# A change to a kernel

A Trainium2 kernel in raw Bass. Each change is traced through the code before it is run; then its result is given, and at the end why.

## The inputs

From the reference program:

~~~python
D_MODEL = 1024
BATCH = 1
SEQ = 1024
DEPTH = 2
N_A_LAYERS = DEPTH // 2
N_B_LAYERS = DEPTH - N_A_LAYERS
CHUNK = 128
SGU_WIDTH = D_MODEL
SGU_GROUPS = 8
SGU_GROUP_DIM = SGU_WIDTH // SGU_GROUPS
HEAD_DIM = 64
N_Q_HEADS = D_MODEL // HEAD_DIM
N_KV_HEADS = 4
Q_PER_KV = N_Q_HEADS // N_KV_HEADS
WINDOW = 128
BLOCK = WINDOW
D_FF = ((8 * D_MODEL // 3 + 255) // 256) * 256
CONV_WIDTH = 3
EPS = 1e-6
kernel_name = "yoco_gmlp_swa_sink_convffn"
_drawn_inputs = setup_inputs
def setup_inputs(seed: int = 0) -> dict:
    key = jax.random.key(seed)
    ks = jax.random.split(key, 20)
    def nrm(k, shape, scale):
        return jax.random.normal(k, shape, jnp.float32) * scale
    def gain(k, shape):
        return 1.0 + 0.1 * jax.random.normal(k, shape, jnp.float32)
    qd = N_Q_HEADS * HEAD_DIM
    return {
        "x": nrm(ks[0], (BATCH, SEQ, D_MODEL), 1.0),
        "a_norm": gain(ks[1], (N_A_LAYERS, D_MODEL)),
        "a_w_in": nrm(ks[2], (N_A_LAYERS, D_MODEL, 2 * SGU_WIDTH), D_MODEL ** -0.5),
        "a_v_norm": gain(ks[3], (N_A_LAYERS, SGU_WIDTH)),
        "a_w_s": nrm(ks[4], (N_A_LAYERS, SGU_GROUPS, CHUNK, CHUNK), CHUNK ** -0.5),
        "a_b_s": gain(ks[5], (N_A_LAYERS, SGU_GROUPS, CHUNK)),
        "a_w_out": nrm(ks[6], (N_A_LAYERS, SGU_WIDTH, D_MODEL), SGU_WIDTH ** -0.5),
        "f_norm": gain(ks[7], (DEPTH, D_MODEL)),
        "f_w_in": nrm(ks[8], (DEPTH, D_MODEL, 2 * D_FF), D_MODEL ** -0.5),
        "f_conv_w": nrm(ks[9], (DEPTH, CONV_WIDTH, 2 * D_FF), CONV_WIDTH ** -0.5),
        "f_conv_b": nrm(ks[10], (DEPTH, 2 * D_FF), 0.02),
        "f_w_out": nrm(ks[11], (DEPTH, D_FF, D_MODEL), D_FF ** -0.5),
        "kv_norm": gain(ks[12], (D_MODEL,)),
        "w_kv": nrm(ks[13], (D_MODEL, 2 * N_KV_HEADS * HEAD_DIM), D_MODEL ** -0.5),
        "k_norm": gain(ks[14], (HEAD_DIM,)),
        "b_norm": gain(ks[15], (N_B_LAYERS, D_MODEL)),
        "b_w_q": nrm(ks[16], (N_B_LAYERS, D_MODEL, qd), D_MODEL ** -0.5),
        "b_q_norm": gain(ks[17], (N_B_LAYERS, HEAD_DIM)),
        "b_sinks": nrm(ks[18], (N_B_LAYERS, N_Q_HEADS), 1.0),
        "b_w_o": nrm(ks[19], (N_B_LAYERS, qd, D_MODEL), qd ** -0.5),
    }
def setup_inputs(seed=0):
    import zlib
    import numpy as np
    out = dict(_drawn_inputs(seed))
    spreads = {}
    factors = {'f_conv_b': 3.245, 'k_norm': 3.597, 'b_norm': 3.514, 'b_q_norm': 3.514, 'b_sinks': 8.0}
    for name, (base, spread) in spreads.items():
        noise = np.random.default_rng([zlib.crc32(name.encode()), seed]).standard_normal(out[name].shape)
        drawn = base * np.exp(spread * noise) if base else spread * noise
        out[name] = __import__('jax').numpy.asarray(drawn.astype(out[name].dtype))
    for name, factor in factors.items():
        out[name] = (out[name] * factor).astype(out[name].dtype)
    return out
~~~

## The kernel

This version passes the check below. Parts that the changes do not touch are left out, as marked.

~~~python
from contextlib import ExitStack
import concourse.bass as bass
from concourse import mybir
P = 128
D = 1024
T = 1024
KT = D // P
NCH = T // P
HALF = T // 2
HD = 64
NKV = 4
QPK = 4
# ... lines 13 to 44 left out
def step_outs(n):
    o = (2 * n + 4) % (2 * KT)
    return [(o // KT, o % KT), (o // KT, o % KT + 1)]
class Count:
    def __init__(self, start=0):
        self.start, self.n, self.i, self.stride, self.first = start, 0, None, 0, 0
# ... lines 51 to 53 left out
    def now(self, off=0):
        v = self.start + self.n + off
        return v if self.i is None else self.i * self.stride + v
    def some(self):
        return self.i is not None or self.start + self.n > 0
    def enter(self, i, stride, first=0):
        self.start, self.n = self.start + self.n - first * stride, 0
        self.i, self.stride, self.first = i, stride, first
    def leave(self, trips):
        assert self.n == self.stride, (self.n, self.stride)
        self.start += self.stride * (trips + self.first)
        self.n, self.i = 0, None
def build(nc, x_t, w_av, w_au, w_ao, w_f_in, w_f_out, w_kv, w_q, w_o, w_s, b_s, params, out_t):
    ctx = ExitStack()
    with ctx:
# ... lines 69 to 79 left out
        small = sb("small", [P, 8, 32], F32)
# ... lines 81 to 87 left out
        v_sb = sb("v_sb", [P, NCH, D], F32, region)
        wst = sb("wst", [P, 8, 2, P], F32R, region)
        bs_bc = sb("bs_bc", [P, 8, P], F32, region)
        vn_hi = sb("vn_hi", [P, NCH, P], F32R, region)
        vn_lo = sb("vn_lo", [P, NCH, P], F32R, region)
# ... lines 93 to 103 left out
        q_sb = sb("q_sb", [P, NKV, NCH, QPK * HD], F32, region)
        k_sb = sb("k_sb", [P, NCH, NKV * HD], F32, region)
        vv_sb = sb("vv_sb", [P, NCH, NKV * HD], F32, region)
# ... lines 107 to 111 left out
        kdup = sb("kdup", [P, NCH, 2, HD], F32, part)
        kT_hi = sb("kT_hi", [P, T], F32R, part)
        kT_lo = sb("kT_lo", [P, T], F32R, part)
        vd_hi = sb("vd_hi", [P, NCH, 2, HD], F32R, part)
        vd_lo = sb("vd_lo", [P, NCH, 2, HD], F32R, part)
# ... lines 117 to 194 left out
        qT_done = sem("qT_done")
        lg_full = sem("lg_full")
        lg_done = sem("lg_done")
# ... lines 198 to 201 left out
        pT_full = sem("pT_full")
# ... lines 203 to 212 left out
        def _(sp):
# ... lines 214 to 229 left out
            def looped(first, trips, body, strides):
                with sp.Fori(first, first + trips) as i:
                    for c, st in zip(use, strides):
                        c.enter(i, st, first)
# ... lines 234 to 276 left out
        def _(pool):
# ... lines 278 to 329 left out
            blk = Count()
            def probabilities(n):
                b0 = 1 if n == 0 else 0
                pool.wait_ge(den_done, blk.add())
                p = lg[:, n % 2, :, b0:2, :].rearrange("p h b s -> p h (b s)")
                nc.gpsimd.tensor_tensor(p, p, small[:, 4 + n % 2, 16:20].unsqueeze(2)
                                        .broadcast_to([P, QPK, P * (2 - b0)]), ALU.mult).then_inc(p_done, 1)
            with pool.Fori(0, NKV) as j:
                blk.enter(j, NCH)
                for n in range(NCH):
                    probabilities(n)
                blk.leave(NKV)
            h_odd(h_hi_f, h_lo_f)
        @block.scalar
        def _(act):
# ... lines 345 to 357 left out
            def root(norm, half):
                c = slice(4 * half, 4 * half + 4)
                act.wait_ge(rec_done, 2 * norm + half + 1)
                nc.scalar.activation(small[:, 2, c], small[:, 3, c], ACT.Sqrt).then_inc(root_done, 1)
# ... lines 362 to 383 left out
            def loop(first, trips, counts, body):
                with act.Fori(first, first + trips) as i:
                    for c, st in counts:
                        c.enter(i, st, first)
# ... lines 388 to 413 left out
            nc.scalar.activation(small[:, 2, 0:NCH], small[:, 3, 0:NCH], ACT.Sqrt).then_inc(vr_root, 1)
# ... lines 415 to 517 left out
                                    (silus, 2), (hi_n, 2), (out_blocks, 4)], body)
                act.wait_ge(out_full[3], out_blocks.now())
                split(s1)
                up_tap(0, PAIRS - 1)
                split(s2)
                product_upper(0)
                up_tap(1, PAIRS - 1)
                product_upper(1)
                out_blocks.add(4)
            ffn(0)
            def f_ready(half, k):
                act.wait_ge(out_free[k % 4], OUTS_F // 4 - 4 + 2 * half + k // 4 + 1)
            def kv_late():
                act.wait_ge(out_full[3], OUTS_F // 4)
                split_scaled(1)
            norm_halves(2, h_hi_b, f_ready, lambda: split_scaled(0), kv_late)
            heads = Count()
            def head_squares(s):
                if heads.some():
                    act.wait_ge(hms_done, heads.now())
                nc.scalar.activation(nrm[:, 0:2, :].rearrange("p a n -> p (a n)"), flat(4 * s, 4),
                                     ACT.Square).then_inc(hsq_done, 1)
            def head_root():
                act.wait_ge(hms_done, heads.add())
                nc.scalar.activation(small[:, 2, :], small[:, 3, :], ACT.Sqrt).then_inc(hroot, 1)
            split_pair(0, split_scaled)
            head_squares(0)
            head_root()
            split_pair(1, split_scaled)
            nc.scalar.activation(vv_sb[:, :, :].rearrange("p n c -> p (n c)"), flat(4, 4),
                                 ACT.Copy).then_inc(cols_free[1], 1)
            def q_body(i):
                for s in range(2):
                    split_pair(s, split_scaled)
                    head_squares(s)
                    head_root()
            loop(0, 2, [(use[0], 2), (use[1], 2), (cols[0], 1), (cols[1], 1), (heads, 2), (halves, 2)], q_body)
            blk = Count()
            grp = Count()
            o_outs = Count(OUTS_F // 4)
            act.wait_ge(cols_free[0], 1 + COLS_ALL)
            act.wait_ge(cols_free[1], 1 + COLS_ALL)
            act.wait_ge(gain_ready, 1)
            def q_upper(j, n):
                nc.scalar.activation(q2[:, :, 0, :],
                                     q_sb[:, bass.ds(j, 1), n, :].rearrange("p a (h d) -> p (a h) d", d=HD),
                                     ACT.Copy).then_inc(q2_hi_done, 1)
            def q_copy(off):
                act.wait_ge(qT_full, blk.now(off))
                nc.scalar.activation(qT[:, :, :].rearrange("p h t -> p (h t)"), flat(6, 1),
                                     ACT.Copy).then_inc(qT_done, 1)
            def p_upper(m):
                st = slice(1 if m == 0 else 0, 2)
                act.wait_ge(pT_full, blk.now(-1))
                nc.scalar.activation(pT_hi[:, st, :], banks[:, 2 + st.start:4, :],
                                     ACT.Copy).then_inc(pT_hi_done, 1)
            def o_upper(m):
                act.wait_ge(o_full, blk.now(-1))
                o_ps = banks[:, 7, :].rearrange("p (m e t) -> p m e t", m=2, e=2)
                for e in range(2):
                    last = nc.scalar.activation(o_hi[e * HD:(e + 1) * HD, :, m * P:(m + 1) * P],
                                                o_ps[e * HD:(e + 1) * HD, :, e, :], ACT.Copy)
                last.then_inc(o_hi_done, 1)
            def v_upper(j, part):
                t = slice(4 * part, 4 * part + 4)
                nc.scalar.activation(vd_hi[:, t, :, :], twice(vv_sb[:, t, bass.ds(j * HD, HD)]),
                                     ACT.Copy).then_inc(vd_hi_done, 1)
            def core(j, first):
                nc.scalar.activation(kdup[:, :, :, :], twice(k_sb[:, :, bass.ds(j * HD, HD)]),
                                     ACT.Copy).then_inc(kdup_done, 1)
                q_upper(j, 0)
                if not first:
                    p_upper(6)
                act.wait_ge(kT_full, grp.add())
                nc.scalar.activation(kT_hi[:, :], flat(0, 2), ACT.Copy,
                                     scale=small[:, 5, 0:1]).then_inc(kT_hi_done, 1)
                q_copy(1)
                v_upper(j, 0)
                q_upper(j, 1)
                if not first:
# ... lines 598 to 616 stand in the diff
                    if not first:
                        if n < 6:
                            o_outs.add()
                        if n == 4:
                            act.wait_ge(out_full[1], o_outs.now(-1))
                            split(0)
                        if n == 6:
                            act.wait_ge(out_full[1], o_outs.now())
                            split(1)
                    if n >= 6:
                        o_outs.add()
                    blk.add()
            core(0, True)
            loop(1, NKV - 1, [(use[0], 1), (use[1], 1), (blk, NCH), (grp, 1), (o_outs, NCH)],
                 lambda j: core(j, False))
            p_upper(6)
            o_upper(6)
            blk.add()
            p_upper(7)
            o_upper(7)
            def b_ready(half, k):
                act.wait_ge(out_free[k % 2], BANKS_B[0] - KT + 4 * half + k // 2 + 1)
            def f_late():
                act.wait_ge(out_full[1], BANKS_B[1] - 2)
                split(0)
            norm_halves(3, h_hi_f, b_ready, lambda: split(2), f_late)
            ffn(1)
        @block.vector
        def _(dve):
            use = [Count() for _ in range(RING)]
            steps = Count()
            def link(ins):
                ins.then_inc(dve_step, 1)
                dve.wait_ge(dve_step, steps.add())
            def split(slot):
                dve.wait_ge(w_hi_done[slot], use[slot].add())
                nc.vector.tensor_tensor(w_lo[:, slot, :], w_raw[:, slot, :], w_hi[:, slot, :].bitcast(F32),
                                        ALU.subtract).then_inc(w_ready[slot], 1)
            def refine(r, root, mean, tmp):
                link(nc.vector.tensor_tensor(tmp, root, root, ALU.mult))
                link(nc.vector.scalar_tensor_tensor(out=tmp, in0=tmp, scalar=-0.5, in1=mean,
                                                    op0=ALU.mult, op1=ALU.mult))
                link(nc.vector.scalar_tensor_tensor(out=r, in0=tmp, scalar=1.5, in1=root,
                                                    op0=ALU.add, op1=ALU.mult))
            def add_square(norm, half, k):
                j = 7 * half + k - 1
                dve.wait_ge(sq_done, 16 * norm + 8 * half + k + 1)
                if j:
                    dve.wait_ge(sq_added, ADDED[norm] + j)
                nc.vector.tensor_tensor(acc[:, half, :], acc[:, half, :], sqs[:, j % 2, :],
                                        ALU.add).then_inc(sq_added, 1)
            def mean_square(norm, half):
                c = slice(4 * half, 4 * half + 4)
                dve.wait_ge(ms_full, 2 * norm + half + 1)
                link(nc.vector.tensor_scalar(small[:, 1, c], banks[:, R_BANK[half], 0:4], 1.0 / D, EPS,
                                             ALU.mult, ALU.add))
                nc.vector.reciprocal(small[:, 3, c], small[:, 1, c]).then_inc(rec_done, 1)
            def diagonals(norm, half):
                c = slice(4 * half, 4 * half + 4)
                dve.wait_ge(root_done, 2 * norm + half + 1)
                refine(small[:, 2, c], small[:, 2, c], small[:, 1, c], small[:, 3, c])
                nc.vector.tensor_tensor(acc[:, half, :].rearrange("p (b t) -> p b t", t=P),
                                        ident[:, :].unsqueeze(1).broadcast_to([P, 4, P]),
                                        small[:, 2, c].unsqueeze(2).broadcast_to([P, 4, P]),
                                        ALU.mult).then_inc(diag_done, 1)
            def h_scaled(norm, half, k, gain):
                if k == 0:
                    dve.wait_ge(r_full, 2 * norm + half + 1)
                t = 8 * half + k
                if t >= 2:
                    dve.wait_ge(h_ready[k % 2], 8 * norm + t // 2)
                x, r = xT[:, k, half * HALF:(half + 1) * HALF], banks[:, R_BANK[half], :]
                if gain is None:
                    nc.vector.tensor_tensor(h_f[:, k % 2, :], r, x, ALU.mult).then_inc(h_f32, 1)
                else:
                    nc.vector.scalar_tensor_tensor(out=h_f[:, k % 2, :], in0=x,
                                                   scalar=par[:, gain + k:gain + k + 1], in1=r,
                                                   op0=ALU.mult, op1=ALU.mult).then_inc(h_f32, 1)
            def h_lower(norm, half, k, h_hi, h_lo):
# ... lines 696 to 730 left out
            def loop(first, trips, counts, body):
                with dve.Fori(first, first + trips) as i:
                    for c, st in counts:
                        c.enter(i, st, first)
# ... lines 735 to 756 left out
            def v_body(i):
                for s in range(2):
# ... lines 759 to 764 left out
                    link(nc.vector.tensor_reduce(small[:, 0, bass.ds(cb * NCH, NCH)], v_sq, AX_X, ALU.add))
            loop(0, 2, [(use[0], 2), (use[1], 2), (cols[0], 1), (cols[1], 1), (steps, 4)], v_body)
            link(nc.vector.tensor_reduce(small[:, 1, 0:NCH], small[:, 0, :].rearrange("p (c n) -> p n c", n=NCH),
                                         AX_X, ALU.add))
            link(nc.vector.tensor_scalar(small[:, 1, 0:NCH], small[:, 1, 0:NCH], 1.0 / D, EPS, ALU.mult, ALU.add))
            nc.vector.reciprocal(small[:, 3, 0:NCH], small[:, 1, 0:NCH]).then_inc(vr_rec, 1)
            dve.wait_ge(vr_root, 1)
            refine(small[:, 2, 0:NCH], small[:, 2, 0:NCH], small[:, 1, 0:NCH], small[:, 3, 0:NCH])
            g_n = Count()
            dve.wait_ge(bs_landed, 16)
            def normalised(g, n):
                vf = nrm[:, 0, :].rearrange("p (n c) -> p n c", c=P)
                nc.vector.tensor_tensor(vf, v_sb[:, :, bass.ds(g * P, P)],
                                        small[:, 2, 0:NCH].unsqueeze(2).broadcast_to([P, NCH, P]),
# ... lines 779 to 782 left out
            def mixed(g, s):
# ... lines 784 to 790 left out
                link(nc.vector.tensor_tensor(m, m, bs_bc[:, bass.ds(g, 1), :].broadcast_to([P, NCH, P]), ALU.add))
# ... lines 792 to 870 left out
                    product(0, i - 1)
                    split(s2)
                    product_lower(0)
                    product(1, i - 1)
                    split(s0)
                    product_lower(1)
                    gate_taps(0, i)
                    split(s1)
                    gate_taps(1, i)
                    split(s2)
                    add_pair_outs(0)
                    split(s0)
                    add_pair_outs(1)
                loop(1, PAIRS - 1, [(use[0], 2), (use[1], 2), (use[2], 2), (tap_n[0], 2), (tap_n[1], 2),
                                    (hi_n, 2), (lo_n, 2), (steps, 4)] + [(c, 4) for c in outs], body)
                split(s1)
                product(0, PAIRS - 1)
                split(s2)
                product_lower(0)
                product(1, PAIRS - 1)
                product_lower(1)
            ffn(0)
            norm_halves(2, h_hi_b, h_lo_b, None, lambda dt: add_out(dt % 4, dt, 0),
                        lambda dt: add_out(dt % 4, dt, 1), lambda: split(0), lambda: split(1))
            heads = Count()
            def head_norm(s, dst):
                n = heads.add()
                dve.wait_ge(hsq_done, n)
                link(nc.vector.tensor_reduce(small[:, 1, :],
                                             nrm[:, 0:2, :].rearrange("p a (h d) -> p (a h) d", d=HD),
                                             AX_X, ALU.add))
                link(nc.vector.tensor_scalar(small[:, 1, :], small[:, 1, :], 1.0 / HD, EPS, ALU.mult, ALU.add))
                nc.vector.reciprocal(small[:, 3, :], small[:, 1, :]).then_inc(hms_done, 1)
                dve.wait_ge(hroot, n)
                refine(small[:, 2, :], small[:, 2, :], small[:, 1, :], small[:, 3, :])
                nc.vector.tensor_tensor(dst, flat(4 * s, 4).rearrange("p (h d) -> p h d", d=HD),
                                        small[:, 2, :].unsqueeze(2).broadcast_to([P, NCH * QPK, HD]),
                                        ALU.mult).then_inc(cols_free[s], 1)
            split(0)
            split(1)
            head_norm(0, k_sb[:, :, :].rearrange("p n (h d) -> p (n h) d", d=HD))
            split(0)
            split(1)
            def q_body(i):
                for s in range(2):
                    split(0)
                    split(1)
                    head_norm(s, q_sb[:, bass.ds(i * 2 + s, 1), :, :]
                              .rearrange("p a n (h d) -> p (a n h) d", d=HD))
            loop(0, 2, [(use[0], 2), (use[1], 2), (heads, 2), (steps, 10)], q_body)
            nc.vector.scalar_tensor_tensor(out=small[:, 5, 0:1], in0=par[:, COL_QG:COL_QG + 1],
                                           scalar=float(HD) ** -0.5, in1=par[:, COL_KG:COL_KG + 1],
                                           op0=ALU.mult, op1=ALU.mult).then_inc(gain_ready, 1)
            dve.wait_ge(gain_ready, 1)
            dve.wait_ge(consts_done, 7)
            blk, grp = Count(), Count()
            sinks = small[:, 5, 4:8]
            top, negm, sink_arg = small[:, 4, 0:4], small[:, 6, 0:4], small[:, 6, 4:8]
            sums, sink_exp = small[:, 7, 0:4], small[:, 7, 4:8]
            def q_lower(j, n, off):
                dve.wait_ge(q2_hi_done, blk.now(off))
                nc.vector.tensor_tensor(q2[:, :, 1, :],
                                        q_sb[:, bass.ds(j, 1), n, :].rearrange("p a (h d) -> p (a h) d", d=HD),
                                        q2[:, :, 0, :].bitcast(F32), ALU.subtract).then_inc(q2_ready, 1)
            def p_lower(m):
                st = slice(1 if m == 0 else 0, 2)
                dve.wait_ge(pT_hi_done, blk.now(-1))
                nc.vector.tensor_tensor(pT_lo[:, st, :], banks[:, 2 + st.start:4, :],
                                        pT_hi[:, st, :].bitcast(F32), ALU.subtract).then_inc(pT_ready, 1)
            def o_lower(m):
                dve.wait_ge(o_hi_done, blk.now(-1))
                o_ps = banks[:, 7, :].rearrange("p (m e t) -> p m e t", m=2, e=2)
                for e in range(2):
                    part = slice(e * HD, (e + 1) * HD)
                    last = nc.vector.tensor_tensor(o_lo[part, :, m * P:(m + 1) * P], o_ps[part, :, e, :],
                                                   o_hi[part, :, m * P:(m + 1) * P].bitcast(F32), ALU.subtract)
                last.then_inc(o_ready, 1)
            def v_lower(j, part, n):
                t = slice(4 * part, 4 * part + 4)
# ... lines 950 to 957 stand in the diff
                q_lower(j, 0, 1)
                if not first:
                    p_lower(6)
                nc.vector.tensor_copy(sinks, par[:, bass.ds(j * QPK + COL_SINK, QPK)])
                for h in range(QPK):
                    last = nc.vector.tensor_scalar(bias_j[:, h, :, :], dist[:, :, :],
                                                   slopes[:, bass.ds(j * QPK + h, 1)], None, ALU.mult)
                last.then_inc(bias_done, 1)
                dve.wait_ge(kT_hi_done, grp.add())
                nc.vector.scalar_tensor_tensor(out=kT_lo[:, :], in0=flat(0, 2), scalar=small[:, 5, 0:1],
# ... lines 968 to 983 stand in the diff
                    for h in range(QPK):
                        last = nc.vector.tensor_tensor_reduce(
                            lg[:, n % 2, h, b0:2, :].rearrange("p b s -> p (b s)"),
                            banks[:, h // 2, h % 2 * 256:h % 2 * 256 + P * (2 - b0)],
                            bias_j[:, h, b0:2, :].rearrange("p b s -> p (b s)"),
                            1.0, sinks[:, h:h + 1], ALU.add, ALU.max, top[:, h:h + 1])
                    last.then_inc(lg_done, 1)
# ... lines 991 to 1004 stand in the diff
                    if not first:
                        if n == 4:
                            split(0)
                        if n == 6:
                            split(1)
                    blk.add()
            core(0, True)
            loop(1, NKV - 1, [(use[0], 1), (use[1], 1), (blk, NCH), (grp, 1), (steps, 2 * NCH), (vds, 2),
                              (outs[0], NCH), (outs[1], NCH)], lambda j: core(j, False))
            p_lower(6)
            add_step_outs(0)
            o_lower(6)
            blk.add()
            p_lower(7)
            add_step_outs(1)
            o_lower(7)
            norm_halves(3, h_hi_f, h_lo_f, COL_F_NORM + KT, nothing,
                        lambda dt: add_out(dt % 2, dt, 1), lambda: split(2), lambda: split(0))
            ffn(1)
            for half in range(2):
                for dt in range(KT):
                    add_out(dt % 4, dt, half)
        @block.tensor
        def _(pe):
            use = [Count() for _ in range(RING)]
            def loop(first, trips, counts, body):
                with pe.Fori(first, first + trips) as i:
                    for c, st in counts:
                        c.enter(i, st, first)
                    body(i)
                    for c, st in counts:
                        c.leave(trips)
            def mean(norm, half, added):
                pe.wait_ge(sq_added, added)
                for t in range(4):
                    mm = nc.tensor.matmul(banks[:, R_BANK[half], t:t + 1], acc[:, half, t * P:(t + 1) * P],
                                          ones[:, 0:1], start=True, stop=True)
                mm.then_inc(ms_full, 1)
            def spread(norm, half):
                pe.wait_ge(diag_done, 2 * norm + half + 1)
                nc.tensor.matmul(banks[:, R_BANK[half], :], ones[:, :], acc[:, half, :], start=True,
                                 stop=True).then_inc(r_full, 1)
            def h_wait(norm, half, k):
                pe.wait_ge(h_ready[k % 2], 8 * norm + 4 * half + k // 2 + 1)
            def three(out, w_h, w_l, m_h, m_l, start, stop, **kw):
                nc.tensor.matmul(out, w_h, m_h, start=start, stop=False, **kw)
                nc.tensor.matmul(out, w_h, m_l, start=False, stop=False, **kw)
                return nc.tensor.matmul(out, w_l, m_h, start=False, stop=stop, **kw)
            cols = [Count(1), Count(1)]
            def columns(s, h_hi, h_lo, norm=None, then=None):
                pe.wait_ge(cols_free[s], cols[s].now())
                for half in range(2):
                    for kh in range(2):
                        if half == 0:
                            pe.wait_ge(w_ready[kh], use[kh].add())
                        for n in range(4 * half, 4 * half + 4):
                            bank, c0 = 4 * s + n // 2, n % 2 * 256
                            for k4 in range(4):
                                k = 4 * kh + k4
                                if norm is not None and n % 4 == 0:
                                    h_wait(norm, half, k)
                                mm = three(banks[:, bank, c0:c0 + 256],
                                           h_hi[:, k, n * P:(n + 1) * P], h_lo[:, k, n * P:(n + 1) * P],
                                           w_hi[:, kh, k4 * 256:(k4 + 1) * 256], w_lo[:, kh, k4 * 256:(k4 + 1) * 256],
                                           k == 0 and n % 2 == 0, k == KT - 1, skip_group_check=True)
                        if half:
                            mm.then_inc(cols_full[s] if kh else cols_half, 1)
                        if then and (half, kh) == (0, 0):
                            then()
                cols[s].add()
            tiles = [Count(), Count()]
            def rows(slot, s, h_hi, h_lo):
                pe.wait_ge(w_ready[slot], use[slot].add())
                if tiles[s].some():
                    pe.wait_ge(tile_free[s], tiles[s].now())
                for half in range(2):
                    tok = slice(half * HALF, (half + 1) * HALF)
                    for k in range(KT):
                        mm = three(banks[:, 2 * s + half, :], w_hi[:, slot, k * P:(k + 1) * P],
# ... lines 1084 to 1132 left out
            def mix(g):
# ... lines 1134 to 1137 left out
                for n in range(NCH):
# ... lines 1139 to 1149 left out
                mix(i * 2 + 2)
                rows(1, 1, h_hi_a, h_lo_a)
            loop(0, 3, [(use[0], 1), (use[1], 1), (tiles[0], 1), (tiles[1], 1), (g_n, 2)], u_body)
            mix(7)
            pe.wait_ge(mix_free, KT)
            def o_tile(s, y_wait):
                pe.wait_ge(w_ready[s], use[s].add())
                for b in (2 * s, 2 * s + 1):
                    if outs[b].some():
                        pe.wait_ge(out_free[b], outs[b].now())
                for k in range(KT):
                    if y_wait:
                        pe.wait_ge(y_ready, k + 1)
                    for half in range(2):
                        tok = slice(half * HALF, (half + 1) * HALF)
                        mm = three(banks[:, 4 + 2 * s + half, :], w_hi[:, s, k * P:(k + 1) * P],
                                   w_lo[:, s, k * P:(k + 1) * P], h_hi_a[:, k, tok], h_lo_a[:, k, tok],
                                   k == 0, k == KT - 1)
                        if k == KT - 1:
                            mm.then_inc(out_full[2 * s + half], 1)
                outs[2 * s].add()
                outs[2 * s + 1].add()
            o_tile(0, True)
            o_tile(1, False)
            def o_body(i):
                o_tile(0, False)
                o_tile(1, False)
            loop(1, 3, [(use[0], 1), (use[1], 1)] + [(c, 1) for c in outs], o_body)
            pairs = Count()
            s0, s1, s2 = FFN_SLOTS
            def ffn(norm, then):
                first_rows(norm, (s0, s1), h_hi_f, h_lo_f, then)
                rows(s2, 0, h_hi_f, h_lo_f)
                rows(s0, 1, h_hi_f, h_lo_f)
                def body(i):
                    rows(s1, 0, h_hi_f, h_lo_f)
                    rows(s2, 1, h_hi_f, h_lo_f)
                    pe.wait_ge(c_ready, pairs.add(2))
                    pair_outs(s0, c_hi_f, c_lo_f)
                    pair_outs(s1, c_hi_f, c_lo_f)
                    rows(s2, 0, h_hi_f, h_lo_f)
                    rows(s0, 1, h_hi_f, h_lo_f)
                loop(1, PAIRS - 1, [(use[0], 2), (use[1], 2), (use[2], 2), (tiles[0], 2), (tiles[1], 2),
                                    (pairs, 2)] + [(c, 4) for c in outs], body)
                pe.wait_ge(c_ready, pairs.add(2))
                pe.wait_ge(w_ready[s1], use[s1].add())
                pe.wait_ge(w_ready[s2], use[s2].add())
            def tail_out(half, dt):
                pair_out(dt % 4, (s1, s2)[dt // 4], dt % 4, half, c_hi_f, c_lo_f)
            def norm_beside(norm, out, at):
                for dt in range(KT):
                    out(1, dt)
                    if dt == at:
                        mean(norm, 0, ADDED[norm] + 7)
                    if dt == at + 2:
                        spread(norm, 0)
                mean(norm, 1, ADDED[norm] + 14)
            for half in range(2):
                mean(1, half, ADDED[1] + 16)
            for half in range(2):
                spread(1, half)
            ffn(1, lambda: None)
            for dt in range(KT):
                tail_out(0, dt)
            norm_beside(2, tail_out, 1)
            columns(0, h_hi_b, h_lo_b, 2, lambda: spread(2, 1))
            columns(1, h_hi_b, h_lo_b)
            def q_body(i):
                columns(0, h_hi_b, h_lo_b)
                columns(1, h_hi_b, h_lo_b)
            loop(0, 2, [(use[0], 2), (use[1], 2), (cols[0], 1), (cols[1], 1)], q_body)
            pe.wait_ge(cols_free[0], cols[0].now())
            pe.wait_ge(cols_free[1], cols[1].now())
            pe.wait_ge(consts_done, 2)
            blk, grp = Count(), Count()
            def q_transpose(off):
                pe.wait_ge(q2_ready, blk.now(off))
                for h in range(QPK):
                    mm = nc.tensor.transpose(banks[:, 6, h * P:(h + 1) * P],
# ... lines 1229 to 1238 stand in the diff
                    nc.tensor.matmul(to, qT[:, h, :], kT_hi[:, k0:k0 + 256], start=True, stop=False)
                    mm = nc.tensor.matmul(to, qT[:, h, :], kT_lo[:, k0:k0 + 256], start=False, stop=True)
                mm.then_inc(lg_full, 1)
            def weighted(m, wait_o):
                pe.wait_ge(pT_ready, blk.now(-1))
                if wait_o:
                    pe.wait_ge(o_ready, blk.now(-2))
                if m in (0, 4):
                    pe.wait_ge(vd_ready, grp.now() * 2 - (1 if m == 0 else 0))
                keys = (1,) if m == 0 else (0, 1)
                for b in keys:
                    v = m - 1 + b
                    mm = three(banks[:, 7, :], vd_hi[:, v, :, :].rearrange("p a d -> p (a d)"),
                               vd_lo[:, v, :, :].rearrange("p a d -> p (a d)"),
                               pT_hi[:, b, :], pT_lo[:, b, :], b == keys[0], b == 1)
                mm.then_inc(o_full, 1)
            def p_transpose(m):
                pe.wait_ge(p_done, blk.now())
                for b in ((1,) if m == 0 else (0, 1)):
                    for h in range(QPK):
                        mm = nc.tensor.transpose(banks[:, 2 + b, h * P:(h + 1) * P],
                                                 lg[:, m % 2, h, b, :], ident[:, :])
                mm.then_inc(pT_full, 1)
            def attn_out(half, dt):
                pair_out(dt % 2, dt // 4, dt % 4, half, o_hi, o_lo)
            def step_out(n, which):
                half, dt = step_outs(n)[which]
                if which == 0:
                    if n == 0 or n == 6:
                        slot = 1 if n == 0 else 0
                        pe.wait_ge(w_ready[slot], use[slot].add())
                    if n == 6:
                        pe.wait_ge(o_ready, blk.now(-2))
                    if n == 2:
                        pe.wait_ge(o_ready, blk.now(-2))
                attn_out(half, dt)
            def core(j, first):
                if not first:
                    step_out(0, 0)
                    pe.wait_ge(lg_done, blk.now())
                pe.wait_ge(kdup_done, grp.add())
                for n in range(NCH):
                    mm = nc.tensor.transpose(banks[:, n // 4, n % 4 * P:(n % 4 + 1) * P],
                                             kdup[:, n, :, :].rearrange("p a d -> p (a d)"), ident[:, :])
# ... lines 1283 to 1301 stand in the diff
                        p_transpose(n - 1)
                    blk.add()
            core(0, True)
            loop(1, NKV - 1, [(use[0], 1), (use[1], 1), (blk, NCH), (grp, 1), (outs[0], NCH), (outs[1], NCH)],
                 lambda j: core(j, False))
            step_out(0, 0)
            weighted(6, True)
            p_transpose(7)
            step_out(0, 1)
            blk.add()
            step_out(1, 0)
            step_out(1, 1)
            weighted(7, True)
            blk.add()
            pe.wait_ge(o_ready, blk.now(-2))
            norm_beside(3, attn_out, 3)
            ffn(3, lambda: spread(3, 1))
            for half in range(2):
                for dt in range(KT):
                    tail_out(half, dt)
def kernel(**inputs):
    import numpy as np
    import concourse.bacc as bacc
    from concourse.bass_utils import run_bass_kernel_spmd
    a = {k: np.asarray(v) for k, v in inputs.items()}
    def by_features(w):
        return w.reshape(KT, P, -1, P).transpose(2, 1, 0, 3).reshape(-1, P, HB)
    def by_columns(w):
        return w.reshape(2, 4, P, -1, 256).transpose(3, 0, 2, 1, 4).reshape(-1, P, HB)
    def by_inputs(w):
        return w.reshape(-1, 2, P, 2, 512).transpose(0, 3, 2, 1, 4).reshape(-1, P, HB)
    def per_tile(g):
        return g.reshape(-1, P).T
    conv = [per_tile(c) for layer in range(2) for c in (*a["f_conv_w"][layer], a["f_conv_b"][layer])]
    params = np.concatenate(
        [per_tile(a["a_norm"]), per_tile(a["f_norm"]), per_tile(a["kv_norm"]), per_tile(a["b_norm"]),
         per_tile(a["a_v_norm"]), np.tile(a["b_q_norm"].reshape(HD, 1), (2, 1)),
         np.tile(a["k_norm"].reshape(HD, 1), (2, 1)), np.tile(a["b_sinks"].reshape(1, -1), (P, 1)), *conv], 1)
    w_in = a["a_w_in"][0]
    arrays = {
        "x_t": a["x"][0].T,
        "w_av": by_columns(w_in[:, D:]),
        "w_au": by_features(w_in[:, :D]),
        "w_ao": by_features(a["a_w_out"][0]),
        "w_f_in": np.concatenate([by_features(w) for w in a["f_w_in"]]),
        "w_f_out": np.concatenate([by_inputs(w) for w in a["f_w_out"]]),
        "w_kv": by_columns(a["w_kv"]),
        "w_q": by_columns(a["b_w_q"][0]),
        "w_o": by_inputs(a["b_w_o"][0]),
        "w_s": a["a_w_s"][0].transpose(2, 0, 1).reshape(P, -1),
        "b_s": a["a_b_s"][0].reshape(-1),
        "params": params,
    }
    nc = bacc.Bacc("TRN2", target_bir_lowering=False, num_devices=1)
    feeds, args = {}, []
    for name, array in arrays.items():
        feeds[f"in_{name}"] = np.ascontiguousarray(array)
        args.append(nc.dram_tensor(f"in_{name}", array.shape, F32, kind="ExternalInput").ap())
    args.append(nc.dram_tensor("out_t", (D, T), F32, kind="ExternalOutput").ap())
    build(nc, *args)
    result = run_bass_kernel_spmd(nc, [feeds], core_ids=[0])
    return np.ascontiguousarray(result.results[0]["out_t"].T).reshape(1, T, D)
~~~

## The check

Each version is built for the chip and then run in the instruction-level simulator with its race detector on. The run must end, and the outputs must be finite and agree with the reference within bounds. A version can fail by a data race, a semaphore race, a deadlock, NaN or inf, wrong values, a read of memory that it has not written, or a refusal by the build. The simulator fills memory that was never written with NaN and refuses most reads of bytes that still belong to an earlier tile.

## Change 1, to the kernel above

~~~diff
--- before.py
+++ after.py
@@ -598,19 +598,19 @@
                     o_upper(6)
                 for n in range(NCH):
                     old = n >= 2 or (n == 1 and not first)
-                    if n and old:
+                    if old:
                         p_upper((n - 2) % NCH)
+                    if n + 1 < NCH:
+                        q_copy(2)
+                    if n + 2 < NCH:
+                        q_upper(j, n + 2)
                     act.wait_ge(negm_done, blk.now(1))
                     b0 = 1 if n == 0 else 0
                     for h in range(QPK):
                         nc.scalar.activation(lg[:, n % 2, h, b0:2, :], lg[:, n % 2, h, b0:2, :], ACT.Exp,
                                              bias=small[:, 6, h:h + 1], accum_out=small[:, 7, h:h + 1])
                     nc.scalar.activation(small[:, 7, 4:8], small[:, 6, 4:8], ACT.Exp).then_inc(exp_done, 1)
-                    if n + 1 < NCH:
-                        q_copy(2)
-                    if n + 2 < NCH:
-                        q_upper(j, n + 2)
-                    if n and old:
+                    if old:
                         o_upper((n - 2) % NCH)
                     if n == 1:
                         v_upper(j, 1)
@@ -950,8 +950,9 @@
                 dve.wait_ge(vd_hi_done, n)
                 nc.vector.tensor_tensor(vd_lo[:, t, :, :], twice(vv_sb[:, t, bass.ds(j * HD, HD)]),
                                         vd_hi[:, t, :, :].bitcast(F32), ALU.subtract).then_inc(vd_ready, 1)
-            def add_step_outs(n):
-                for half, dt in step_outs(n):
+            def add_step_outs(n, which=(0, 1)):
+                for w in which:
+                    half, dt = step_outs(n)[w]
                     add_out(dt % 2, dt, half)
             vds = Count()
             def core(j, first):
@@ -968,16 +969,21 @@
                                                in1=kT_hi[:, :].bitcast(F32), op0=ALU.mult,
                                                op1=ALU.subtract).then_inc(kT_ready, 1)
                 if not first:
-                    add_step_outs(0)
+                    add_step_outs(0, (0,))
                 v_lower(j, 0, vds.add())
                 if not first:
                     o_lower(6)
                 dve.wait_ge(bias_done, grp.now())
+                q_lower(j, 1, 2)
                 for n in range(NCH):
                     old = n >= 2 or (n == 1 and not first)
                     b0 = 1 if n == 0 else 0
                     dve.wait_ge(lg_full, blk.now(1))
-                    if n + 1 < NCH:
+                    if n >= 2 or not first:
+                        dve.wait_ge(pT_full, blk.now(-1))
+                    if n == 0:
+                        nc.vector.memset(small[:, 4, 28:29], 0.0)
+                    elif n + 1 < NCH:
                         q_lower(j, n + 1, 2)
                     else:
                         p_lower(n - 2)
@@ -991,14 +997,14 @@
                     dve.wait_ge(lg_done, blk.now(1))
                     link(nc.vector.tensor_scalar(negm, top, -1.0, None, ALU.mult))
                     nc.vector.tensor_tensor(sink_arg, negm, sinks, ALU.add).then_inc(negm_done, 1)
-                    if n and old and n + 1 < NCH:
+                    if old and n + 1 < NCH:
                         p_lower((n - 2) % NCH)
-                    if (n and not first) or n >= 6:
-                        add_step_outs(n)
+                    if not first or n >= 6:
+                        add_step_outs(n, (0, 1) if n else (1,))
                     dve.wait_ge(exp_done, blk.now(1))
                     link(nc.vector.tensor_tensor(small[:, 4, 8:12], sums, sink_exp, ALU.add))
                     nc.vector.reciprocal(small[:, 4 + n % 2, 16:20], small[:, 4, 8:12]).then_inc(den_done, 1)
-                    if n and old:
+                    if old:
                         o_lower((n - 2) % NCH)
                     if n == 1:
                         v_lower(j, 1, vds.add())
@@ -1229,10 +1235,10 @@
                                              q2[:, h, :, :].rearrange("p a d -> p (a d)").bitcast(F32),
                                              ident[:, :])
                 mm.then_inc(qT_full, 1)
-            def logits(n):
-                pe.wait_ge(qT_done, blk.now(1))
+            def logits(n, off):
+                pe.wait_ge(qT_done, blk.now(off))
                 if n:
-                    pe.wait_ge(lg_done, blk.now())
+                    pe.wait_ge(lg_done, blk.now(off - 1))
                 k0 = max(n - 1, 0) * P
                 for h in range(QPK):
                     to = banks[:, h // 2, h % 2 * 256:(h % 2 + 1) * 256]
@@ -1283,19 +1289,19 @@
                 mm.then_inc(kT_full, 1)
                 q_transpose(1)
                 if not first:
-                    step_out(0, 1)
                     weighted(6, True)
                     p_transpose(7)
                 pe.wait_ge(kT_ready, grp.now())
+                logits(0, 1)
                 for n in range(NCH):
-                    logits(n)
-                    has_outs = (n and not first) or n >= 6
-                    if has_outs:
-                        step_out(n, 0)
                     if n + 1 < NCH:
                         q_transpose(2)
-                    if has_outs:
+                    if (n and not first) or n >= 6:
+                        step_out(n, 0)
+                    if not first or n >= 6:
                         step_out(n, 1)
+                    if n + 1 < NCH:
+                        logits(n + 1, 2)
                     if n >= 2 or (n == 1 and not first):
                         weighted((n - 2) % NCH, not first or n > 2)
                     if n:
~~~

### Trace

1. Hunks in order.
- ACT loop: `q_copy(2)` and `q_upper(j, n + 2)` move ahead of the `negm_done` wait. This touches qT, bank 6, q2 and `qT_full`. `n and old` becomes `old`.
- DVE `add_step_outs`: gains `which`.
- DVE core: only output 0 of step 0 stays in the preamble. `q_lower(j, 1, 2)` moves before the loop. A `pT_full` wait and a memset of small[:,4,28:29] are new. Output 1 of step 0 moves into body 0.
- PE `logits(n, off)`: waits are parametrised.
- PE core: `logits(0, 1)` comes before the loop. Body n now runs q_transpose(n+1), both outs, logits(n+1), weighted(n-2), p_transpose(n-1). Touched are banks 0-7, `lg_done` and `qT_done`.

2. `old` is `n >= 2 or (n == 1 and not first)`, false at n=0 in every case. Dropping `n and` changes nothing.

3. Can early `q_copy(2)` overwrite qT while logits(n) reads it? It waits `qT_full, blk.now(2)`, value 8j+n+2, raised by q_transpose(n+1) in PE body n. logits(n) is issued earlier: before the loop for n=0, in body n-1 otherwise. The Trainium skill's TensorE page says matmuls start and complete in program order, so that increment follows the logits(n) reads. Ordered.

4. Bank 6: q_transpose(n+1) overwrites what q_copy reads for block n. logits(n) waits `qT_done, blk.now(off)`. For n=0 that is 8j+1. For logits(n) in body n-1 it is 8j+(n-1)+2 = 8j+n+1. The transpose follows that wait on the PE queue, so the copy has finished.

5. q2: `q_upper(j, n+2)` writes the upper half after q_copy has seen `qT_full`, so the transpose of block n+1 has read both halves. That transpose itself waited for `q2_ready`, so q_lower(n+1) has read the upper half too. The preamble `q_lower(j, 1, 2)` waits `q2_hi_done` >= 8j+2. Those increments are q_upper(0) and q_upper(1), and the second follows q_copy(1), hence the transpose of block 0. At n=1, q_lower(j,2,2) waits 8j+3, raised in ACT body 0. At n=6, q_lower(j,7,2) waits 8j+8, raised in ACT body 5. At n=7 none is needed. Eight q_lower calls per group remain: block 0, block 1 and blocks 2..7.

6. Banks 0 and 1: logits(n+1, 2) waits `lg_done, blk.now(1)` = 8j+n+1, the DVE reduction of block n, before overwriting. logits(0,1) has no such wait, but `kT_ready` shows that ACT and DVE have read the kT transposes there. Before those transposes, core waits `lg_done` >= 8j, block 7 of the last group. No PE write meets a reader of these banks.

7. lg has two slots. Previously lg_full(n) implied p_transpose(n-2). Now logits(n) is issued before p_transpose(n-2) in body n-1, so that implication is gone. Does the new wait replace it? It is `pT_full, blk.now(-1)`.
- First group, n=2: value 1, p_transpose(0), slot 0. n=1 skips the wait, and slot 1 has had no earlier block.
- n=7, first group: value 6, p_transpose(5), slot 1.
- j=1, n=0: value 7, p_transpose(6), slot 0. n=1: value 8, p_transpose(7), issued in the preamble.

The reduction into lg follows this wait each time. The reciprocal row small[:,4+n%2,16:20] also had this protection against Pool's read for block n-2.

8. Banks 2 and 3: p_transpose(n-1) follows weighted(n-2), which waits `pT_ready, blk.now(-1)`, raised by p_lower(n-2). p_lower in turn waits for p_upper. pT_hi and pT_lo are rewritten only after `pT_full` of block n-2, which follows weighted(n-3). In the j>=1 preamble, weighted(6) still precedes p_transpose(7).

9. Bank 7 and o: weighted(n-2) waits `o_ready, blk.now(-2)`, so o_lower(n-3) has read the bank. step_outs gives n=0:(0,4),(0,5), n=1:(0,6),(0,7), n=2:(1,0),(1,1), n=5:(1,6),(1,7), n=6:(0,0),(0,1), n=7:(0,2),(0,3). Half 0 of o is rewritten from o_upper(0), which needs `o_full` of weighted(0) in body 2, after the moved step_out(0,1) and step 1. Half 1 block 4 is rewritten at n=6, after step 5. Step 2 waits `o_ready` 8j, raised by o_lower(7) in DVE body 1. Step 6 waits 8j+4, raised by o_lower(3) in DVE body 5.

10. Output pairing: for j>=1, PE issues step_out(0,0) in the preamble, (0,1) in body 0, then two per body. DVE adds `(0,)` in the preamble, `(1,)` at n=0 and both afterwards. That is 16 per group, eight per bank, which matches `(outs[0], NCH), (outs[1], NCH)`. In the first group both sides act only at n=6 and 7. The epilogue uses the default `which`, matching PE's two step_outs for each of steps 0 and 1. The bodies of `pair_out` and `add_out` are left out, so their own waits are not traced. ACT's slot reuse at n=4 waits for outs through step 3, and at n=6 through step 5. The w_ready wait stays with output 0, earlier on the same queue.

11. Is there a cycle? Preamble, j=1:
- DVE q_lower(0) and p_lower(6) need ACT q_upper(0) and p_upper(6), neither behind new work.
- PE weighted(6) and p_transpose(7) follow q_transpose(1). p_done 8 comes from the previous body 7.
- DVE output 0 needs PE's first step_out. o_lower(6) needs weighted(6) and ACT o_upper(6). q_lower(1) needs ACT q_upper(1), before that.
- logits(0) needs kT_ready and q_copy(1).

Then DVE body 0 gets lg_full and runs lg. Its output 1 needs PE body 0: q_transpose(1) had q_lower(1) from the preamble, then step_out(0,1). No return edge.

12. Middle body n=4: DVE needs lg_full from PE body 3 and p_transpose(2), also body 3, then q_lower(5). PE transposes block 5 and runs its outs, freed by DVE body 3. ACT copies qT without waiting for negm. PE logits(5) needs that copy and lg_done of body 4, both available. ACT exp, den and o_lower follow. Could ACT's q_copy block p_lower? p_upper precedes q_copy, and q_copy needs only DVE's early q_lower. At n=7, DVE runs p_lower(5) before lg. ACT body 7 starts with p_upper(5), needing pT_full from PE body 6, whose logits(7) needs lg_done of body 6. It closes, and no logits(8) is issued.

13. The memset writes an SBUF fp32 column on VectorE, a legal operand. No printed reader in this phase uses column 28 of row 4; top is 0:4, the sum 8:12, the reciprocal 16:20. `link` calls remain two per block, so `(steps, 2 * NCH)` holds. negm is rewritten only after the previous `exp_done`, and sums only after `negm_done`, which follows the DVE read of the old sums.

14. vd and kT: v_upper(j,1) still follows o_upper(7), hence weighted(7). v_upper(j,0) still follows q_copy(1), after the last weighted(4). kT_hi is rewritten after `kT_full`, which follows logits(7) on PE. No new writer joins any semaphore; `pT_full` only gains a second waiter.

15. Weighing: no fault was found in the printed lines. The riskiest new access is DVE's write of lg[:, n%2] once logits runs ahead of the p transposes. It is closed by `dve.wait_ge(pT_full, blk.now(-1))` with its exact condition `n >= 2 or not first`. The remaining doubt lies in left-out helpers. The forecast is a pass.

Verdict before the run: it passes the check (chance of passing: 91 in 100).

### Result

The version passed the check.

## Why change 1 passed

A near version deadlocked:

~~~text
DeadlockException: Deadlock detected!
simulate(): machine quiescent with 28 timeline(s) still parked — deadlock:
  core 0 I-1350: parked on SemWait { wait: SyncWait { sync_type: semaphore, id: 180, ant_name: Some("qT_full"), wait_mode: sem_ge_reg, wait_value: None, wait_reg: Some("Activation_tmp_1347") }, receive_overhead_ns: 8 }
  core 0 I-2966: parked on SemWait { wait: SyncWait { sync_type: semaphore, id: 144, ant_name: Some("out_full1"), wait_mode: sem_ge_reg, wait_value: None, wait_reg: Some("DVE_tmp_2961") }, receive_overhead_ns: 7 }
[cut]
~~~

From that version to this one:

~~~diff
--- before.py
+++ after.py
@@ -951,6 +951,7 @@
                 nc.vector.tensor_tensor(vd_lo[:, t, :, :], twice(vv_sb[:, t, bass.ds(j * HD, HD)]),
                                         vd_hi[:, t, :, :].bitcast(F32), ALU.subtract).then_inc(vd_ready, 1)
-            def add_step_outs(n):
-                for half, dt in step_outs(n):
+            def add_step_outs(n, which=(0, 1)):
+                for w in which:
+                    half, dt = step_outs(n)[w]
                     add_out(dt % 2, dt, half)
             vds = Count()
@@ -969,5 +970,5 @@
                                                op1=ALU.subtract).then_inc(kT_ready, 1)
                 if not first:
-                    add_step_outs(0)
+                    add_step_outs(0, (0,))
                 v_lower(j, 0, vds.add())
                 if not first:
@@ -999,6 +1000,6 @@
                     if old and n + 1 < NCH:
                         p_lower((n - 2) % NCH)
-                    if (n and not first) or n >= 6:
-                        add_step_outs(n)
+                    if not first or n >= 6:
+                        add_step_outs(n, (0, 1) if n else (1,))
                     dve.wait_ge(exp_done, blk.now(1))
                     link(nc.vector.tensor_tensor(small[:, 4, 8:12], sums, sink_exp, ALU.add))
~~~

The riskiest spot is the start of a group with `first` false. PE's preamble now issues only `step_out(0, 0)`. Output 1, `(0, 5)` on `out_full[1]`, comes in PE body 0, behind `q_transpose(2)` for block 1. That transpose waits for `q2_ready` from `q_lower(j, 1, 2)`, which DVE issues after its preamble additions.

The line that keeps this right is `add_step_outs(0, (0,))`. DVE then waits only for an output already issued, reaches `q_lower(j, 1, 2)`, and takes output 1 in body 0 through `(0, 1) if n else (1,)`.

The near version kept `add_step_outs(0)` there. Its message parks I-2966 on `out_full1` with a DVE register, and I-1350 on `qT_full` with an Activation register. These fit DVE waiting for output 1 and ACT waiting in `q_copy(2)` for the transpose of block 1. PE parked on `q2_ready` is likely, as the list is cut. The rule comes from the code: an in-order queue must not wait for a result whose producer needs a later instruction of that same queue.

The lg reuse is kept separately by `dve.wait_ge(pT_full, blk.now(-1))`, since `lg_full` no longer implies the older transpose. Removing that wait was not run.

The trace in hindsight. The forecast was right. Step 11 decided it: DVE's preamble output 0 needs only PE's first step_out, and q_lower(1) comes before PE body 0 has to transpose block 1. Step 10 supplied the pairing, 16 outputs and eight per bank in each group after the first, which recounts correctly. The lg counts of step 7 (1, 6, 7 and 8) also hold.

Step 10 left the waits in `pair_out` and `add_out` untraced because their bodies are not printed. The pass settles that doubt for the simulator run only; it shows nothing about timing on a chip.

To carry over. When a producer instruction is moved later on its queue, check that nothing issued after the consumer's wait on the consumer's queue is needed to reach the producer's new place.
